# A change to a kernel

A Trainium2 kernel in raw Bass. Each change is traced through the code before it is run; then its result is given, and at the end why.

## The inputs

From the reference program:

~~~python
D_MODEL = 1024
BATCH = 1
SEQ = 512
DEPTH = 2
DEC_BATCH = 8
DEC_SEQ = 4
PAST_LEN = 2048
PAGE_SIZE = 128
N_EVEN = (DEPTH + 1) // 2
N_ODD = DEPTH // 2
EPS = 1e-6
D_FF = ((8 * D_MODEL // 3 + 255) // 256) * 256
POOL_WIDTH = D_MODEL // 4
POOL_WINDOWS = (2, 4, 8, 16)
POOL_GROUPS = len(POOL_WINDOWS)
POOL_GDIM = POOL_WIDTH // POOL_GROUPS
POOL_BUF = max(POOL_WINDOWS) - 1
ML_HEADS = 4
ML_WIDTH = D_MODEL - POOL_WIDTH
ML_DH = ML_WIDTH // ML_HEADS
ML_CHUNK = 64
FORGET_BIAS = 3.0
EVEN_IN = POOL_WIDTH + 4 * ML_WIDTH + 2 * ML_HEADS
NSA_HEADS = 12
HEAD_DIM = 64
NSA_WIDTH = NSA_HEADS * HEAD_DIM
KV_HEADS = 2
GQ = NSA_HEADS // KV_HEADS
KV_W = KV_HEADS * HEAD_DIM
CMP_STRIDE = 16
CMP_BLOCK = 2 * CMP_STRIDE
CMP_LEAD = CMP_BLOCK // CMP_STRIDE - 1
SEL_BLOCK = 64
RATIO = SEL_BLOCK // CMP_STRIDE
SEL_TOPN = 16
WINDOW = 512
Q_BLOCK = 64
CONV_CH = D_MODEL - NSA_WIDTH
CONV_K = 3
ODD_IN = NSA_WIDTH + 6 * KV_W + 3 * NSA_HEADS + 3 * CONV_CH
~~~

The reference program's inputs, by name, type and shape:

~~~text
x_prompt: float32 [1, 512, 1024]
x_sample: float32 [8, 4, 1024]
state_pool: float32 [1, 8, 15, 256]
state_mlstm_c: float32 [1, 8, 4, 192, 192]
state_mlstm_n: float32 [1, 8, 4, 192]
state_mlstm_m: float32 [1, 8, 4]
cache_nsa_kv: float32 [1, 160, 128, 4, 2, 64]
state_win_kv: float32 [1, 8, 512, 2, 2, 64]
state_conv: float32 [1, 8, 2, 256]
page_table: int32 [8, 16]
norm_g: float32 [2, 3, 1024]
final_g: float32 [1024]
w_ffn_in: float32 [2, 2, 1024, 5632]
w_ffn_out: float32 [2, 2, 2816, 1024]
w_in_even: float32 [1, 1024, 3336]
b_gate_even: float32 [1, 8]
w_pool: float32 [1, 4, 64, 64]
pool_scale: float32 [1, 256]
w_out_even: float32 [1, 1024, 1024]
w_in_odd: float32 [1, 1024, 2340]
cmp_pos_w: float32 [1, 2, 32]
cmp_w: float32 [1, 2, 64, 64]
cmp_b: float32 [1, 2, 64]
conv_w: float32 [1, 3, 256]
w_out_odd: float32 [1, 1024, 1024]
~~~

## The kernel

This version passes the check below. Parts that the changes do not touch are left out, as marked.

~~~python
from contextlib import ExitStack
import numpy as np
import concourse.bass as bass
from concourse import mybir
F32 = mybir.dt.float32
F32R = mybir.dt.float32r
I32 = mybir.dt.int32
ALU = mybir.AluOpType
ACT = mybir.ActivationFunctionType
AX = mybir.AxisListType
ds = bass.ds
D = 1024
NK = D // 128
SEQ = 512
# ... lines 15 to 17 left out
T = SEQ + TS
HALF = T // 2
SPLIT = SEQ - HALF
# ... lines 21 to 23 left out
DFF = 2816
NF = DFF // 128
# ... lines 26 to 29 left out
KTILES = 5
# ... lines 31 to 38 left out
STEPS_FFN = NF // 2 + 8
# ... lines 40 to 51 left out
def make_consts():
    parts, at = [], {}
    def put(name, a):
# ... lines 55 to 57 left out
        at[name] = (sum(x.shape[1] for x in parts), full.shape[1])
# ... lines 59 to 63 left out
    put("eps", np.full((128, 1), EPS))
    put("mean", np.full((128, 128), 1.0 / D))
# ... lines 66 to 106 left out
NCONST = CONSTS.shape[1]
# ... lines 108 to 120 left out
class Chain:
    def __init__(self, eng, sem):
        self.eng, self.sem, self.n, self.moving = eng, sem, 0, 0
    def after(self, ins):
        ins.then_inc(self.sem, 1)
        self.n += 1
        self.eng.wait_ge(self.sem, self.n + self.moving)
# ... lines 128 to 135 left out
def trunk(nc, x_prompt, x_sample, state_pool, state_mlstm_c, state_mlstm_n, state_mlstm_m,
          cache_nsa_kv, state_win_kv, state_conv, page_table,
          norm_g, final_g, w_ffn_in, w_ffn_out, w_in_even, b_gate_even, w_pool, pool_scale,
          w_out_even, w_in_odd, cmp_pos_w, cmp_w, cmp_b, conv_w, w_out_odd, consts,
# ... lines 140 to 142 left out
    with ctx:
# ... lines 144 to 146 left out
        def sem(name):
            return ctx.enter_context(nc.semaphore(name))
# ... lines 149 to 161 left out
        h_hi, h_lo = over("h_hi", "h", 0, [128, NK, T]), over("h_lo", "pages_t", 0, [128, NK, T])
        GC = 12
        g_hi = over("g_hi", "arena_t", 0, [128, GC, T])
        g_lo = over("g_lo", "arena_t", GC * T, [128, GC, T])
        w_split = over("w_split", "pages_t", NK * T, [128, 2, 2, 2048])
        h_raw = pages_t[:, NK * T + 8192:NK * T + 8192 + 4 * T].rearrange("p (i t) -> p i t", i=4)
        cst = sb("cst", [128, NCONST])
        vecs = sb("vecs", [128, 64])
        ns = sb("ns", [128, 5 * T])
        pt = sb("pt", [1, NB * NPG], I32)
        ps = ctx.enter_context(nc.psum_tensor("ps", [128, 8, 512], F32))
        def const(name, rows=128):
            a, n = CAT[name]
            return cst[0:rows, a:a + n]
        ident, ones = const("ident"), const("ones")
        gain = lambda r, c: vecs[:, 8 * r + c:8 * r + c + 1]
        V_POOL, V_CONV = 56, 58
# ... lines 179 to 196 stand in the diff
        down_free = sem("down_free")
        hraw_ready, hhi_ready = sem("hraw_ready"), sem("hhi_ready")
        y_flipped, y_copied, y_stored = sem("y_flipped"), sem("y_copied"), sem("y_stored")
        stored = sem("stored")
# ... lines 201 to 207 stand in the diff
        def use_step(pe, n, moved=0):
            pe.wait_ge(weights_in[n % 2], 32 * (n // 2 + 1) + moved)
        def slot(n, *shape):
            v = ring[:, n % 2, 0:int(np.prod(shape))]
            if len(shape) == 2:
                return v.rearrange("p (k n) -> p k n", k=shape[0])
            return v.rearrange("p (a k n) -> p a k n", a=shape[0], k=shape[1])
        def load(sp, n, out_in, moved=0, split=None):
            if split is None:
                sp.wait_ge(step_done, n - 1 + moved)
            elif n >= 2:
                sp.wait_ge(split_lo, split + moved)
# ... lines 220 to 222 left out
        PART = 38
        UP_AT, DOWN_AT = (0, 20), (12, 30)
        def part_views(n, m):
            u = m % 2
            if m < 12 or 20 <= m < 30:
                raw = slot(n, 2, NK, 256)[:, :, :, 128 * u:128 * u + 128]
                hl = [w_split[:, u, i, :].rearrange("p (a k n) -> p a k n", a=2, k=NK) for i in range(2)]
            else:
                k = PASSES[m >= 30][1]
# ... lines 232 to 237 stand in the diff
            after_mixer = f in (1, 3)
            def up(j, at, i4=0, j2=False):
                n = base + j
                v = slot(n, 2, NK, 256)
                load(sp, n, [(v[:, 0], w_in[:, :, ds(at, 256)]),
                             (v[:, 1], w_in[:, :, ds(at + DFF, 256)])],
                     i4, None if j2 else PART * f + 2 * j - 2)
            def down(j, p, at, i4):
                n = base + j
                k0, k = PASSES[p]
                v = slot(n, k, 256)
                load(sp, n, [(v[:, 0:6], w_out[:, k0:k0 + 6, ds(at, 256)]),
                             (v[:, 6:k], w_out[:, k0 + 6:k0 + k, ds(at, 256)])], i4, PART * f + 2 * j - 2)
            for j in range(2):
                up(j, 256 * j, 0, after_mixer)
            with sp.Fori(0, 2) as i:
                for u in range(2):
                    up(2 + u, i * 512 + 512 + 256 * u, i * 4)
            with sp.Fori(0, 2) as i:
                for u in range(2):
                    down(6 + u, 0, i * 512 + 256 * u, i * 4)
            with sp.Fori(0, 2) as i:
                for u in range(2):
                    up(10 + u, i * 512 + 1536 + 256 * u, i * 4)
            up(14, 2560)
            with sp.Fori(0, 2) as i:
                for u in range(2):
                    down(15 + u, 1, i * 512 + 256 * u, i * 4)
        def pe_ffn(pe, f, base):
            r = FFN_NORM[f]
            def product(b, w_hi, w_lo, x_hi, x_lo, first, last):
                for q, (w, v) in enumerate(((w_hi, x_hi), (w_hi, x_lo), (w_lo, x_hi))):
                    for s in range(2):
                        mm = pe.matmul(ps[:, b + s, 0:HALF], w, v[:, HALF * s:HALF * s + HALF],
                                       start=first and q == 0, stop=last and q == 2)
                return mm
            def up(m, i):
                u, c = m % 2, m if m < 12 else m - 8
# ... lines 276 to 286 stand in the diff
                k0, n = PASSES[p]
                _, hi, lo = part_views(base, m)
                pe.wait_ge(split_lo, PART * f + m + 1 + moved)
                c = m - DOWN_AT[p]
                pe.wait_ge(down_free, DOWN_BASE[r] + 10 * p + c + 1 + moved)
# ... lines 292 to 311 stand in the diff
                if p == 0:
                    with pe.Fori(0, 2) as i:
                        for j in range(4):
                            down(DOWN_AT[0] + j, 0, i * 4)
# ... lines 316 to 328 stand in the diff
            n = base + m // 2
            raw, hi, _ = part_views(n, m)
            act.wait_ge(weights_in[n % 2], 32 * (n // 2 + 1) + moved * 32)
            if PART * f + m >= 2:
                act.wait_ge(part_done, PART * f + m - 1 + moved * 4)
            act.copy(hi, raw).then_inc(split_hi, 1)
        def dve_split(dve, f, base, m, i=None):
            moved = 0 if i is None else i
            raw, hi, lo = part_views(base + m // 2, m)
            dve.wait_ge(split_hi, PART * f + m + 1 + moved * 4)
            dve.tensor_tensor(lo, raw, hi.bitcast(F32), ALU.subtract).then_inc(split_lo, 1)
        def dve_first_part(dve, f, base):
            raw, hi, _ = part_views(base, 0)
            dve.wait_ge(weights_in[base % 2], 32 * (base // 2 + 1))
            dve.tensor_copy(hi, raw).then_inc(split_hi, 1)
            dve_split(dve, f, base, 0)
# ... lines 345 to 353 stand in the diff
                    for j in range(4):
                        up(UP_AT[p] + j, i, None)
                for j in range(8, n):
                    up(UP_AT[p] + j, 0, None)
                for j in range(NK):
                    if p == 0 or j < 6:
# ... lines 360 to 377 stand in the diff
            for p, (k0, n) in enumerate(PASSES):
                with dve.Fori(0, 2) as i:
                    for j in range(4):
                        up(UP_AT[p] + j, p, i)
                for j in range(8, n):
                    up(UP_AT[p] + j, p, 0)
                    if j == n - 2:
                        dve.wait_ge(up_free, 24 * f + 2 + k0 + n - 1)
                        dve.sem_inc(down_free, 2)
# ... lines 387 to 396 stand in the diff
                    dve.wait_ge(step_done, base + per * (u + 1) + i * (2 * per))
                    for c in range(2):
                        xs = x[:, ds(i * 4 + 2 * u + c, 1)].rearrange("p a (s t) -> p (a s) t", s=2)
                        add = dve.scalar_tensor_tensor(out=xs, in0=banks(4 * u + 2 * c), scalar=scale,
                                                       in1=xs, op0=ALU.mult, op1=ALU.add)
# ... lines 402 to 487 stand in the diff
            k, m = in_.shape[0], int(np.prod(in_.shape[1:]))
            if k == 128 and m == 128:
# ... lines 490 to 498 stand in the diff
                    pe.wait_ge(x_copied, t - 1)
                    pe.wait_ge(x_taken, t - 1)
                for c in range(NK):
                    mm = flip(pe, ps[:, 2 * (t % 2) + c // 4, 128 * (c % 4):128 * (c % 4) + tok_tile(t)],
# ... lines 503 to 509 stand in the diff
            sp.dma_start(gain_rows[58:64, :], conv_w[0].rearrange("j (c p) -> (j c) p", p=128)).then_inc(inputs_in, 16)
            for t in range(4):
                sp.dma_start(xt[:, t, :], x_prompt[0, 128 * t:128 * t + 128, :]).then_inc(x_in[t], 16)
            sp.dma_start(xt[0:TS, 4, :], x_sample.rearrange("b t n -> (b t) n")).then_inc(x_in[4], 16)
# ... lines 514 to 526 stand in the diff
        def pe_final(pe):
            pe.wait_ge(h_ready, NK * 7)
            for t in range(KTILES):
                w = tok_tile(t)
                if t >= 2:
                    pe.wait_ge(y_copied, t - 1)
                for c in range(NK):
                    mm = flip(pe, ps[0:w, 4 + 2 * (t % 2) + c // 4, 128 * (c % 4):128 * (c % 4) + 128],
                              h[:, c, 128 * t:128 * t + w])
                mm.then_inc(y_flipped, 1)
        def act_final(act):
            for t in range(KTILES):
# ... lines 539 to 541 left out
                act.copy(yt[0:w, t, :].rearrange("p (b n) -> p b n", b=2), ps[0:w, b:b + 2, :]).then_inc(y_copied, 1)
# ... lines 543 to 545 left out
            act.wait_ge(y_stored, 16 * KTILES)
        A, G = Arena(arena_t, A_SIZE), Arena(pages_t, G_SIZE)
        qT, kT, ogT = A.take(6, T), A.take(6, T), A.take(6, T)
        vtok = A.take(KTILES, 768)
        acol, wkcol, dec_b = A.take(KTILES, H4), A.take(KTILES, H4), A.take(H4)
# ... lines 551 to 589 left out
        hot = lambda hd, n: const("onehot4", 4)[:, hd:hd + 1].broadcast_to([4, n])
# ... lines 591 to 596 left out
        esplit_hi, esplit_lo, epart_done, epart_out = (sem(n) for n in (
            "esplit_hi", "esplit_lo", "epart_done", "epart_out"))
# ... lines 599 to 621 left out
        def load_even(sp):
# ... lines 623 to 625 left out
            load(sp, n, [(v[:, :, 0:256], w[:, :, 0:256]), (v[:, :, 256:264], w[:, :, 3328:3336])], 0, PART - 2)
            for i in range(6):
                n = STEP_EVEN + 1 + i
                v = slot(n, NK, 512)
                if i == 0:
                    sp.wait_ge(split_lo, PART)
# ... lines 632 to 643 left out
            with sp.Fori(0, 2) as i:
# ... lines 645 to 659 left out
        def dve_even_first(dve):
            raw, hi, lo = even_part(0)
# ... lines 662 to 664 left out
            dve.tensor_copy(eight(hi[:, :, 0:32]), raws)
            dve.tensor_copy(hi[:, :, 32:36], raw[:, :, 4:8]).then_inc(esplit_hi, 1)
            dve.wait_ge(esplit_hi, 1)
            dve.tensor_tensor(eight(lo[:, :, 0:32]), raws, eight(hi[:, :, 0:32]).bitcast(F32), ALU.subtract)
            dve.tensor_tensor(lo[:, :, 32:36], raw[:, :, 4:8], hi[:, :, 32:36].bitcast(F32), ALU.subtract
                              ).then_inc(esplit_lo, 1)
        def act_even_split(act, m):
            n = STEP_EVEN + m // 2
            raw, hi, _ = even_part(m)
            act.wait_ge(weights_in[n % 2], 32 * (n // 2 + 1))
            if m >= 2:
                act.wait_ge(epart_done, m - 1)
            act.copy(hi, raw).then_inc(esplit_hi, 1)
        def dve_even_split(dve, m):
            raw, hi, lo = even_part(m)
            dve.wait_ge(esplit_hi, m + 1)
            dve.tensor_tensor(lo, raw, hi.bitcast(F32), ALU.subtract).then_inc(esplit_lo, 1)
        def pool_even(po, C):
            po.wait_ge(down_free, DOWN_BASE[1])
# ... lines 684 to 694 left out
            po.wait_ge(h_ready, NK * 2)
# ... lines 696 to 699 left out
            for e, a, b in ((uep, w2p, w4p), (ues, w2s, w4s)):
                v = lambda t, lo, hi: t[..., lo:hi]
# ... lines 702 to 716 left out
            for c in range(2):
                po.tensor_tensor(ms[:, c], ms[:, c], ues[:, c, :, 15:15 + NT], ALU.subtract).then_inc(mixed_ready, 1)
# ... lines 719 to 777 left out
        def pe_out(pe, q, base, u, i, rhs):
            n = base + u
            use_step(pe, n, i * 32)
            pe.wait_ge(down_free, DOWN_BASE[q] + u + 1 + i * 2)
# ... lines 782 to 788 left out
        def pe_even(pe):
            def chunk(m, c, rows_m):
                u = m % 2
                _, hi, lo = even_part(m)
                for k in range(NK):
                    if m == 0:
                        pe.wait_ge(h_ready, NK + k + 1)
# ... lines 796 to 822 left out
            def flip_gates():
# ... lines 824 to 833 left out
                flip(pe, ps[0:NB, 0, 64:68], drow[0:4, 96:104]).then_inc(cols_flip, 1)
# ... lines 835 to 858 left out
            pe.sem_inc(step_done, 7)
# ... lines 860 to 873 left out
        def pe_even_heads(pe):
# ... lines 875 to 905 left out
            def weigh(out, lhs, w):
                for j in range(4):
                    at = 128 * j
                    mm = pe.matmul(out[:, at:at + 128], lhs(j), w[:, at:at + 128], start=(j == 0), stop=True,
                                   skip_group_check=True)
                    if j < 3:
                        o, n = OFF[j]
                        pe.matmul(out[:, at + 128:SEQ], lhs(j), w[:, o:o + n], start=(j == 0), stop=False,
                                  skip_group_check=True)
# ... lines 915 to 1052 left out
        def act_even(act):
# ... lines 1054 to 1056 left out
            act.activation(g_l[0:4], g_e[0:4], ACT.Ln, bias=1.0).then_inc(gl_ready, 1)
            act_even_split(act, 2)
            act.wait_ge(epart_done, 2)
            for c in range(2):
                for s, lo, hi, at in ((0, 0, HALF, 0), (1, 0, SPLIT, HALF)):
                    act.copy(uep[:, c, 15 + at:15 + at + hi - lo], ps[:, 4 + 2 * c + s, lo:hi]).then_inc(u_ready, 1)
                last = ps[:, 5 + 2 * c, SPLIT:HALF]
                act.copy(u_last[:, c, :], last)
                act.copy(ues[:, c, :, 15:15 + NT], last.rearrange("p (b t) -> p b t", b=NB)).then_inc(u_ready, 1)
            act.sem_inc(epart_out, 1)
# ... lines 1067 to 1071 left out
            act.copy(u_rows[0:15, 0], ps[0:15, 5, 0:256]).then_inc(rows_ready, 1)
            act.copy(u_rows[0:TS, 1], ps[0:TS, 6, 0:256]).then_inc(rows_ready, 1)
# ... lines 1074 to 1130 left out
            for hd in range(H4):
# ... lines 1132 to 1137 left out
                act.copy(c_new_p[hd % 2][0:EC + 1], ps[0:EC + 1, 7, 0:2 * DH]).then_inc(cp_ready, 1)
            act.wait_ge(kflip_done, 7)
            act.copy(ktokd[:, 0:512], ps[:, 0, :]).then_inc(ktok_ready, 1)
            act.copy(ktokd[:, 512:768], ps[:, 1, 0:256]).then_inc(ktok_ready, 1)
# ... lines 1142 to 1158 left out
            for n in range(NB * H4):
# ... lines 1160 to 1162 left out
                act.copy(cT[n % 8][0:EC], ps[0:EC, n % 2, 0:2 * DH].rearrange("p (d e) -> p d e", d=2)).then_inc(cT_ready, 1)
                if n == 23:
                    act.wait_ge(cq_done, 4)
                    act.copy(y_tok[0], ps[:, 7, 0:2 * DH]).then_inc(dact_ready, 1)
            act.wait_ge(cq_done, 8)
            act.copy(y_tok[1], ps[:, 2, 0:2 * DH]).then_inc(dact_ready, 1)
        def dve_even(dve, C):
            dve.wait_ge(epart_done, 1)
            dve.wait_ge(ein, 64)
            dve.tensor_scalar(halves(g_i[0:4]), banks(0, 4), b_i[0:4], None, ALU.add).then_inc(gf_ready, 1)
            C.after(dve.tensor_copy(halves(g_f[0:4]), ps[32:36, 0:2, 0:HALF]))
            dve.tensor_scalar(g_f[0:4], g_f[0:4], b_f[0:4], None, ALU.add).then_inc(gf_ready, 1)
# ... lines 1175 to 1202 left out
            dve.tensor_tensor(drow[0:4, 96:104], m0[0:4], Ms[:, :, 3], ALU.subtract).then_inc(gate_rows, 1)
            dve.tensor_scalar(g_wk[0:4, 0:SEQ], g_a[0:4, 0:SEQ], M[:, SEQ - 1:SEQ], None, ALU.subtract).then_inc(gate_rows, 1)
            dve.tensor_tensor(g_wk[0:4, SEQ:T].rearrange("p (b t) -> p b t", b=NB), as_,
                              Ms[:, :, 3].unsqueeze(2).broadcast_to([4, NB, NT]), ALU.subtract).then_inc(gate_rows, 1)
# ... lines 1207 to 1217 left out
            dve.tensor_tensor(wkb[0:TS], wkcol[0:TS, 4].unsqueeze(2).broadcast_to([TS, H4, NB]),
                              const("of_batch", TS).unsqueeze(1).broadcast_to([TS, H4, NB]), ALU.mult).then_inc(cols_ready, 1)
# ... lines 1220 to 1237 left out
            def weighted(hd):
                w = wt[hd % 2]
                dve.wait_ge(w_ready, 4 * hd + 4)
                for b, lo, n in ((0, 0, 512), (1, 512, 512), (2, 1024, 256)):
                    dve.wait_ge(s_done, 3 * hd + b + 1)
                    dve.tensor_tensor(w[:, lo:lo + n], w[:, lo:lo + n], ps[:, b, 0:n], ALU.mult).then_inc(sT_ready, 1)
# ... lines 1244 to 1286 left out
            for n in range(NB * H4):
# ... lines 1288 to 1291 left out
                dve.scalar_tensor_tensor(out=c, in0=c, scalar=dec_s[0:EC, hd, b:b + 1], in1=ps[0:EC, 3 + b % 4, 0:2 * DH],
                                         op0=ALU.mult, op1=ALU.add).then_inc(cn_ready, 1)
            dve.wait_ge(dd_done, 3)
            for hd in range(H4):
                dve.scalar_tensor_tensor(out=nS[0:NB, hd], in0=nS[0:NB, hd], scalar=dec_b[0:NB, hd:hd + 1],
                                         in1=ps[0:NB, hd // 2, DH * (hd % 2):DH * (hd % 2) + DH],
                                         op0=ALU.mult, op1=ALU.add).then_inc(ddve_ready, 1)
# ... lines 1299 to 1302 left out
            dve.sem_inc(down_free, 2)
# ... lines 1304 to 1325 left out
        bias = ns[:, 0:4 * SEQ].rearrange("p (u g k) -> p u g k", u=2, g=2)
# ... lines 1327 to 1407 left out
        def pool_odd(po, C):
            po.wait_ge(h_ready, NK * 5)
# ... lines 1410 to 1414 left out
            for kv in range(2):
                for c in range(9):
                    lo, hi = max(0, 16 * (c - 1)), min(128, 16 * (c - 1) + 32)
                    j = lo - 16 * (c - 1)
                    po.dma_start(cmp_a[lo:hi, kv, c:c + 1],
                                 cmp_pos_w[0, kv, j:j + hi - lo].rearrange("(j o) -> j o", o=1)).then_inc(cm_in, 16)
# ... lines 1421 to 1479 left out
        def pool_queries(po):
# ... lines 1481 to 1488 left out
            def cmp_shift(p):
                po.wait_ge(cs_stats, 2 * p + 1)
                po.tensor_tensor(blocks(p), blocks(p), wide(mc[:, p % 2]), ALU.subtract).then_inc(cs_pool, 1)
# ... lines 1492 to 1545 left out
        def compress(pe, b, at, src, rows_pages, kv, cols):
            pe.matmul(ps[:, b, at:at + cols], ident, zeros[:, 0:cols], start=True, stop=False, skip_group_check=True)
            for p in range(rows_pages):
                lo = 1 if p == 0 else 0
                hi = 8 if p == rows_pages - 1 else 9
# ... lines 1551 to 1554 left out
        def pe_odd(pe):
            pe.wait_ge(h_ready, NK * 5)
# ... lines 1557 to 1585 left out
            for p in range(GQ):
# ... lines 1587 to 1599 left out
                if p % 3 == 2:
                    pe.sem_inc(step_done, 1)
# ... lines 1602 to 1727 left out
        def pe_pair(pe, i, last=False):
# ... lines 1729 to 1771 left out
            pe.matmul(ps[:, 4, 128:128 + NCS], const("same_query"), pcS[:, 0:NCS], start=True, stop=True).then_inc(imp_done, 1)
# ... lines 1773 to 1782 left out
            flip(pe, ps[0:NCS, 5, 0:128], pcS[:, 0:NCS]).then_inc(tp_done, 1)
# ... lines 1784 to 1803 left out
        def act_odd(act):
            for u in range(2):
                act.wait_ge(step_done, STEP_ODD + u + 1)
                for t in range(KTILES):
                    r = tok_tile(t)
                    act.copy(kvtok[0:r, t, 384 * u:384 * u + 384], ps[0:r, (5 * u + t) % 8, 0:384]).then_inc(kv_ready, 1)
# ... lines 1810 to 1812 left out
            for c in range(2):
                act.copy(halves(bgT[:, c]), banks(2 * c)).then_inc(bg_ready, 1)
            act.wait_ge(cg_done, 1)
            for c in range(2):
                act.copy(halves(cgT[:, c]), banks(4 + 2 * c)).then_inc(cg_ready, 1)
            s = HD ** -0.5
            for p in range(GQ):
                b = 4 + 2 * (p % 2)
                act.wait_ge(q_done, p + 1)
                act.mul(qTp[:, p, 0:HALF], ps[:, b, 0:HALF], -s).then_inc(q_ready, 1)
                act.mul(qTp[:, p, HALF:SEQ], ps[:, b + 1, 0:SPLIT], -s).then_inc(q_ready, 1)
                if p == 0:
                    act.wait_ge(zeroed, 8)
                for g in range(2):
                    r = slice(64 * g, 64 * g + 64)
                    act.mul(qB[r, :, 32 * g + 4 * p:32 * g + 4 * p + NT],
                            ps[r, b + 1, SPLIT:HALF].rearrange("p (b t) -> p b t", b=NB), s).then_inc(q_ready, 1)
            act.wait_ge(ktf_done, 1)
            for kt, b in ((ktS, 4), (ktW, 6)):
                act.copy(kt[:, 0:SEQ], ps[:, b, :]).then_inc(kt_ready, 1)
                act.copy(kt[:, SEQ:T], ps[:, b + 1, 0:TS]).then_inc(kt_ready, 1)
            act.wait_ge(prefix_flip, 2)
            act.copy(cvs[:, :, :, 0:2], ps[:, 0, 0:4 * NB].rearrange("p (c b j) -> p c b j", c=2, b=NB)).then_inc(prefix_ready, 1)
# ... lines 1836 to 1840 left out
            act.copy(c_rows[0:2, 0], ps[0:2, 4, 0:256]).then_inc(rows_ready, 1)
            act.copy(c_rows[0:2 * NB, 1], ps[0:2 * NB, 5, 0:256]).then_inc(rows_ready, 1)
            act.wait_ge(kc_done, 1)
            act.wait_ge(cm_in, 16 * 27)
            act.activation(kcT_p, ps[:, 2, 0:32], ACT.Identity, bias=k_bias).then_inc(kc_ready, 1)
# ... lines 1846 to 1850 left out
        def act_queries(act):
# ... lines 1852 to 1858 left out
            for s in range(NU + 5):
# ... lines 1860 to 1862 left out
                if s >= 4 and s - 4 < NU:
# ... lines 1864 to 1867 left out
                    act.copy(probT[s % 2][:, 0, 0:n], ps[:, 4, 0:n]).then_inc(pt_act, 1)
# ... lines 1869 to 1872 left out
                if k == 3 and p < GQ:
                    act.wait_ge(cs_flip, p + 1)
                    act.copy(ptC[:, p % 2], ps[:, 6 + p % 2, 256:512]).then_inc(ptc_ready, 1)
                if k == 4 and p >= 1:
                    act.wait_ge(pv_done, 8 * p)
                    act.copy(oT[:, p - 1, 0:SEQ], ps[:, 6 + (p - 1) % 2, :]).then_inc(o_ready, 1)
        def act_pre(act, i):
            act.wait_ge(sums_done, i + 1)
            act.copy(pre_k.rearrange("p a b n -> p (a b n)"), ps[:, 0, :]).then_inc(sums_ready, 1)
            act.wait_ge(pre_done, i + 2)
            act.copy(preS.rearrange("p a n -> p (a n)"), ps[:, 1, :]).then_inc(pre_ready, 1)
        def act_pair(act, i, last=False):
            act.wait_ge(kc_done, i + 2)
            act.activation(kcS.rearrange("p b n -> p (b n)"), ps[:, 2, 0:256], ACT.Identity, bias=k_bias).then_inc(kc_ready, 1)
            for c in range(5):
# ... lines 1888 to 1891 left out
                act.copy(ktc[c % 2], ps[:, b:b + 2, :]).then_inc(ktc_ready, 1)
# ... lines 1893 to 1896 left out
            for k, (s, m) in enumerate(((sW, 2), (sS, 1))):
                act.wait_ge(negs_ready, i * 2 + k + 1)
                act.activation(s, s, ACT.Exp, bias=mx[:, m:m + 1], accum_out=rs[:, m:m + 1]).then_inc(exps_ready, 1)
# ... lines 1900 to 1902 left out
            for b in range(3):
                act.copy(pT[:, 4 * b:4 * b + 4].rearrange("p t q -> p (t q)"), ps[:, b, :]).then_inc(pTa_ready, 1)
        def dve_odd(dve, C):
            dve.wait_ge(step_done, STEP_ODD + 4)
            dve.wait_ge(cg_ready, 2)
            for c in range(2):
# ... lines 1909 to 1911 left out
                C.after(dve.tensor_tensor(cvs[:, c, :, 2:2 + NT], cgT[:, c, SEQ:T].rearrange("p (b t) -> p b t", b=NB),
                                          ps[:, 2 * c + 1, SPLIT:HALF].rearrange("p (b t) -> p b t", b=NB), ALU.mult))
# ... lines 1914 to 1916 left out
            dve.tensor_tensor(vc_p, ps[:, 3, 0:128], v_bias, ALU.add).then_inc(vc_ready, 1)
# ... lines 1918 to 1921 left out
            dve.sem_inc(pair_free, 1)
            per = 28
            with dve.Fori(0, NB // 2) as i:
                C.loop(i, per, lambda: dve_pair(dve, C, i))
            C.skip(per * (NB // 2 - 1))
            dve.sem_inc(down_free, 2)
            dve_add(dve, 4, STEP_OOUT, 1, 1.0)
        def dve_queries(dve, C):
            ns_ = const("neg_slope")
            slope = lambda p, g: ns_[:, GQ * g + p:GQ * g + p + 1]
            gates = lambda t: t.rearrange("p t (g i a) -> p t g i a", g=2, i=GQ)
            def biases(p):
                for g in range(2):
                    C.after(dve.tensor_scalar(bias[:, p % 2, g], const("dist"), slope(p, g), -1.0, ALU.mult, ALU.mult))
            def scores(s):
# ... lines 1937 to 1941 left out
                for g in range(2):
                    dve.tensor_tensor_reduce(out=prob[s % 6][:, g, 0:n], in0=bias[:, p % 2, g, SEQ - n:SEQ],
                                             in1=ps[:, 2 * (s % 2) + g, 0:n], scale=1.0, scalar=3e38,
                                             op0=ALU.add, op1=ALU.min, accum_out=mn[:, s % 6, g:g + 1]
# ... lines 1946 to 1954 left out
            def cmp_max(p):
                dve.wait_ge(cs_done, 2 * p + 2)
                for g in range(2):
                    at = slice(128 * g, 128 * g + 128)
                    C.after(dve.scalar_tensor_tensor(out=sc_p[:, p % 2, at], in0=const("dist_cmp"), scalar=slope(p, g),
                                                     in1=ps[:, 6 + p % 2, at], op0=ALU.mult, op1=ALU.subtract))
                C.after(dve.tensor_reduce(mc[:, p % 2], sc_p[:, p % 2].rearrange("p (j n) -> p j n", n=32), AX.X, ALU.max))
                dve.tensor_scalar(mc[:, p % 2], mc[:, p % 2], -1e20, None, ALU.max).then_inc(cs_stats, 1)
            def cmp_coef(p):
                c = cc[:, p % 2]
                dve.wait_ge(cs_exp, p + 1)
                C.after(dve.tensor_reduce(c, sc_p[:, p % 2].rearrange("p (j n) -> p j n", n=32), AX.X, ALU.add))
# ... lines 1967 to 1990 left out
        def dve_pair(dve, C, i):
            nsr = const("neg_slope_row")
            dve.tensor_scalar(qP, qB[:, ds(i * 2, 2)], 1.0, None, ALU.mult).then_inc(qP_ready, 1)
            dve.tensor_scalar(eP[0:TS], const("row_token", TS)[:, ds(i * 128, 128)], 1.0, None, ALU.mult).then_inc(qP_ready, 1)
            dve.wait_ge(kc_done, i + 2)
            dve.tensor_tensor(vcS[0:NCS], ps[0:NCS, 3, 0:256].rearrange("p (b n) -> p b n", b=2),
                              v_bias[0:NCS].unsqueeze(1).broadcast_to([NCS, 2, 128]), ALU.add).then_inc(vc_ready, 1)
            pc = pcS[:, 0:NCS]
            dve.wait_ge(scs_done, i + 1)
            C.after(dve.scalar_tensor_tensor(out=pc, in0=const("dist_cmp_s")[:, 0:NCS], scalar=nsr, in1=ps[:, 4, 0:NCS],
                                             op0=ALU.mult, op1=ALU.add))
            C.after(dve.tensor_reduce(mx[:, 0:1], pc, AX.X, ALU.max))
            dve.tensor_scalar(mx[:, 0:1], mx[:, 0:1], -1e20, -1.0, ALU.max, ALU.mult).then_inc(negc_ready, 1)
            def evacuate(c):
                dve.wait_ge(sk_done, i * 5 + c + 1)
                b = ps[:, 2 + c % 2, :]
                if c < 4:
                    e = dve.scalar_tensor_tensor(
                        out=sS[:, 512 * c:512 * c + 512].rearrange("p (b k) -> p b k", b=8),
                        in0=const("dist_blk").unsqueeze(1).broadcast_to([128, 8, 64]), scalar=nsr,
                        in1=b.rearrange("p (b k) -> p b k", b=8), op0=ALU.mult, op1=ALU.add)
                else:
                    e = dve.scalar_tensor_tensor(out=sW[:, 0:512], in0=const("dist_win"), scalar=nsr, in1=b,
                                                 op0=ALU.mult, op1=ALU.add)
# ... lines 2015 to 2024 left out
            dn = const("dist_new")[:, ds(i * TS, TS)]
            dve.sem_inc(waited, 1)
            for s, at, b in ((sS, PAST, 0), (sW, 512, TS)):
                C.after(dve.scalar_tensor_tensor(out=s[:, at:at + TS], in0=dn, scalar=nsr, in1=ps[:, 5, b:b + TS],
                                                 op0=ALU.mult, op1=ALU.add))
            C.after(dve.tensor_tensor(g36, ps[:, 5, 64:64 + 3 * NH].rearrange("p (h c) -> p h c", c=3),
                                      const("row_head").unsqueeze(2).broadcast_to([128, NH, 3]), ALU.mult))
            C.after(dve.tensor_reduce(gs, g36.rearrange("p h c -> p c h"), AX.X, ALU.add))
# ... lines 2033 to 2038 left out
            C.after(dve.tensor_reduce(score[:, 0:NBLK - 1], four[:, 0:NBLK - 1], AX.X, ALU.add))
            C.after(dve.tensor_tensor(score[:, 0:NBLK - 1], score[:, 0:NBLK - 1], four[:, 1:NBLK, 0], ALU.add))
            C.after(dve.memset(score[:, 0:1], 1e30))
            C.after(dve.memset(score[:, NBLK - 2:NBLK], 1e30))
            for src, dst in ((score, score2), (score2, score)):
                dve.sem_inc(waited, 1)
                C.after(dve.max(top8, src))
                dve.sem_inc(waited, 1)
                C.after(dve.match_replace(dst, top8, src, -3e38))
            C.after(dve.tensor_scalar(score2, score, -1e38, -1e30, ALU.is_gt, ALU.mult))
            C.after(dve.tensor_tensor(blk_add, score2, const("blk_base"), ALU.add))
            sb_ = sS[:, 0:PAST].rearrange("p (b k) -> p b k", k=64)
            C.after(dve.tensor_tensor(sb_, sb_, blk_add[:, 0:NBLK - 1].unsqueeze(2).broadcast_to([128, NBLK - 1, 64]), ALU.add))
# ... lines 2052 to 2064 left out
            C.after(dve.scalar_tensor_tensor(out=o_s, in0=ps[:, 6, 128:256], scalar=gs[:, 1:2], in1=o_s,
                                             op0=ALU.mult, op1=ALU.add))
            dve.scalar_tensor_tensor(out=o_s, in0=ps[:, 6, 256:384], scalar=gs[:, 2:3], in1=o_s,
                                     op0=ALU.mult, op1=ALU.add).then_inc(os_ready, 1)
# ... lines 2069 to 2075 left out
            dve.sem_inc(pair_free, 1)
        block = ctx.enter_context(nc.Block())
        @block.sync
        def _(sp):
            sp_load(sp)
            load_ffn(sp, 0, 0)
            load_even(sp)
            sp.wait_ge(cp_stored, 32 * H4)
            load_ffn(sp, 1, STEP_FFN1)
            load_ffn(sp, 2, STEP_FFN2)
            load_odd(sp)
            load_ffn(sp, 3, STEP_FFN3)
# ... lines 2088 to 2099 stand in the diff
            pe_norm(pe, 0)
            pe_ffn(pe, 0, 0)
            pe_norm(pe, 1)
            pe_even(pe)
            pe_norm(pe, 2)
            pe_ffn(pe, 1, STEP_FFN1)
            pe_norm(pe, 3)
            pe_ffn(pe, 2, STEP_FFN2)
            pe_norm(pe, 4)
# ... lines 2109 to 2154 left out
def kernel(**inputs):
# ... lines 2156 to 2161 left out
    for name in _INS + ["consts"]:
        a = CONSTS if name == "consts" else _np.ascontiguousarray(inputs[name])
# ... lines 2164 to 2170 left out
~~~

## The check

Each version is built for the chip and then run in the instruction-level simulator with its race detector on. The run must end, and the outputs must be finite and agree with the reference within bounds. A version can fail by a data race, a semaphore race, a deadlock, NaN or inf, wrong values, a read of memory that it has not written, or a refusal by the build. The simulator fills memory that was never written with NaN and refuses most reads of bytes that still belong to an earlier tile.

## Change 1, to the kernel above

~~~diff
--- before.py
+++ after.py
@@ -179,18 +179,19 @@
         sq = [ns[:, i * T:(i + 1) * T] for i in (0, 1)]
         sil = [ns[:, i * T:(i + 1) * T] for i in (2, 3)]
         rinv = ns[:, 4 * T:5 * T]
+        sq_sum = h_raw[:, 3]
         def halves(ap):
             return ap.rearrange("p (s t) -> p s t", s=2)
         def banks(b, rows=128):
             return ps[0:rows, b:b + 2, 0:HALF]
-        consts_in, inputs_in = sem("consts_in"), sem("inputs_in")
+        inputs_in = sem("inputs_in")
         x_in = [sem(f"x_in_{t}") for t in range(KTILES)]
         weights_in = [sem("weights_in_0"), sem("weights_in_1")]
         step_done = sem("step_done")
-        vecs_flip, vecs_ready = sem("vecs_flip"), sem("vecs_ready")
+        vecs_ready = sem("vecs_ready")
         x_flipped, x_copied, x_taken = sem("x_flipped"), sem("x_copied"), sem("x_taken")
         sq_ready, sq_used = sem("sq_ready"), sem("sq_used")
-        rms_ready, rinv_ready, h_ready = sem("rms_ready"), sem("rinv_ready"), sem("h_ready")
+        acc_ready, rms_ready, rinv_ready, h_ready = sem("acc_ready"), sem("rms_ready"), sem("rinv_ready"), sem("h_ready")
         split_hi, split_lo = sem("split_hi"), sem("split_lo")
         part_done = sem("part_done")
         sil_ready, up_free, gated_ready = sem("sil_ready"), sem("up_free"), sem("gated_ready")
@@ -201,7 +202,7 @@
         vchain = sem("vchain")
         scratch_stored = sem("scratch_stored")
         n_stored = [0]
-        ghi_ready = sem("ghi_ready")
+        ghi_ready, scaled_ready = sem("ghi_ready"), sem("scaled_ready")
         DOWN_BASE = [0, 20, 26, 46, 66, 72, 92]
         FFN_NORM = (0, 2, 3, 5)
         SPLIT_NORM = (0, 1, 2, 3, 5)
@@ -232,6 +233,10 @@
                 raw = slot(n, k, 256)[:, :, 128 * u:128 * u + 128]
                 hl = [w_split[:, u, i, 0:128 * k].rearrange("p (k n) -> p k n", k=k) for i in range(2)]
             return raw, hl[0], hl[1]
+        def up_bank(m):
+            return 4 * (1 - m % 2) if m < 12 else 4 * (m % 2)
+        def down_bank(c, p):
+            return 2 * (c % 2) + (4, 0)[p]
         def load_ffn(sp, f, base):
             w_in = w_ffn_in[f // 2, f % 2].rearrange("(k p) n -> p k n", p=128)
             w_out = w_ffn_out[f // 2, f % 2].rearrange("(k p) n -> p k n", p=128)
@@ -276,11 +281,15 @@
                 _, hi, lo = part_views(base, m)
                 pe.wait_ge(split_lo, PART * f + m + 1 + i * 4)
                 pe.wait_ge(up_free, 24 * f + c + 1 + i * 4)
+                if m == 1:
+                    pe.wait_ge(rms_ready, r + 1)
                 for k in range(NK):
                     if m == 0:
                         pe.wait_ge(h_ready, NK * r + k + 1)
+                        if k == 6:
+                            pe_mean(pe, r)
                     for ab in range(2):
-                        mm = product(4 * u + 2 * ab, hi[:, ab, k], lo[:, ab, k], h_hi[:, k], h_lo[:, k],
+                        mm = product(up_bank(m) + 2 * ab, hi[:, ab, k], lo[:, ab, k], h_hi[:, k], h_lo[:, k],
                                      k == 0, k == NK - 1)
                 mm.then_inc(part_done, 1)
             def down(m, p, moved):
@@ -292,20 +301,20 @@
                 for k in range(n):
                     if c == 0 and k == n - 1:
                         pe.wait_ge(gated_ready, 24 * f + 2 + k0 + n)
-                    mm = product(2 * (c % 2), hi[:, k], lo[:, k], g_hi[:, k], g_lo[:, k], k == 0, k == n - 1)
+                    mm = product(down_bank(c, p), hi[:, k], lo[:, k], g_hi[:, k], g_lo[:, k], k == 0, k == n - 1)
                 mm.then_inc(part_done, 1)
-            def mean(c, moved):
-                pe.wait_ge(sq_ready, NK * (r + 1) + c + 1 + moved)
-                for s in range(2):
-                    mm = pe.matmul(ps[:, 6 + s, 0:HALF], const("mean"), sq[c % 2][:, HALF * s:HALF * s + HALF],
-                                   start=(c == 0), stop=(c == NK - 1), skip_group_check=True)
-                mm.then_inc(sq_used, 1)
             for p, (k0, n) in enumerate(PASSES):
                 if p == 1:
                     pe.wait_ge(down_free, DOWN_BASE[r] + 10)
-                with pe.Fori(0, n // 4) as i:
-                    for j in range(4):
-                        up(UP_AT[p] + j, i)
+                    with pe.Fori(0, n // 4) as i:
+                        for j in range(4):
+                            up(UP_AT[p] + j, i)
+                else:
+                    for m in range(4):
+                        up(m, 0)
+                    with pe.Fori(1, n // 4) as i:
+                        for j in range(4):
+                            up(4 + j, i - 1)
                 for m in range(n // 4 * 4, n):
                     up(UP_AT[p] + m, 0)
                 pe.wait_ge(gated_ready, 24 * f + 1 + k0 + n)
@@ -316,13 +325,9 @@
                     continue
                 down(DOWN_AT[1], 1, 0)
                 down(DOWN_AT[1] + 1, 1, 0)
-                pe.wait_ge(up_free, 24 * f + 24)
-                mean(0, 0)
                 with pe.Fori(0, 3) as i:
                     for j in range(2):
                         down(DOWN_AT[1] + 2 + j, 1, i * 2)
-                        mean(1 + j, i * 2)
-                mean(7, 0)
             pe.sem_inc(step_done, STEPS_FFN)
         def act_split(act, f, base, m, i=None):
             moved = 0 if i is None else i
@@ -345,9 +350,8 @@
         def act_ffn(act, f, base):
             def up(m, i, nxt):
                 u, c = m % 2, m if m < 12 else m - 8
-                act.wait_ge(part_done, PART * f + m + 1 + i * 4)
-                act.wait_ge(gated_ready, 24 * f + c + 1 + i * 4)
-                act.activation(halves(sil[u]), banks(4 * u), ACT.Silu).then_inc(sil_ready, 1)
+                act.wait_ge(scaled_ready, NF * f + c + 1 + i * 4)
+                act.activation(sil[u], sil[u], ACT.Silu).then_inc(sil_ready, 1)
                 act_split(act, f, base, m + 2, i)
             for p, (k0, n) in enumerate(PASSES):
                 with act.Fori(0, 2) as i:
@@ -360,18 +364,25 @@
                         act_split(act, f, base, DOWN_AT[p] + j + 2)
                     if p == 1:
                         act.wait_ge(down_free, DOWN_BASE[FFN_NORM[f]] + 13 + j)
+                        if f == 1:
+                            act_hi(act, 3, j)
                         square(act, FFN_NORM[f] + 1, j)
         def dve_ffn(dve, f, base):
             r = FFN_NORM[f]
             def up(m, p, i):
                 u, c = m % 2, m if m < 12 else m - 8
                 at = i * 4 + (c - PASSES[p][0])
+                b = up_bank(m)
+                dve.wait_ge(part_done, PART * f + m + 1 + i * 4)
+                dve.tensor_tensor(halves(sil[u]), banks(b), halves(rinv), ALU.mult).then_inc(scaled_ready, 1)
                 dve.wait_ge(sil_ready, NF * f + c + 1 + i * 4)
-                dve.tensor_tensor(halves(sil[u]), halves(sil[u]), banks(4 * u + 2), ALU.mult).then_inc(up_free, 1)
+                dve.tensor_tensor(halves(sil[u]), halves(sil[u]), banks(b + 2), ALU.mult).then_inc(up_free, 1)
                 hi = g_hi[:, ds(at, 1)].rearrange("p a t -> p (a t)")
                 dve.wait_ge(up_free, 24 * f + c + 3 + i * 4)
+                dve.tensor_tensor(sil[u], sil[u], rinv, ALU.mult).then_inc(ghi_ready, 1)
+                dve.wait_ge(ghi_ready, 2 * (NF * f + c) + 1 + i * 8)
                 dve.tensor_scalar(hi, sil[u], 1.0, None, ALU.mult).then_inc(ghi_ready, 1)
-                dve.wait_ge(ghi_ready, NF * f + c + 1 + i * 4)
+                dve.wait_ge(ghi_ready, 2 * (NF * f + c) + 2 + i * 8)
                 dve.tensor_tensor(g_lo[:, ds(at, 1)].rearrange("p a t -> p (a t)"), sil[u], hi.bitcast(F32),
                                   ALU.subtract).then_inc(gated_ready, 1)
                 dve_split(dve, f, base, m + 2, i)
@@ -387,10 +398,14 @@
                 for c in range(NK):
                     m = DOWN_AT[p] + c
                     dve.wait_ge(part_done, PART * f + m + 1)
-                    dve.scalar_tensor_tensor(out=halves(x[:, c]), in0=banks(2 * (c % 2)), scalar=0.5,
+                    dve.scalar_tensor_tensor(out=halves(x[:, c]), in0=banks(down_bank(c, p)), scalar=0.5,
                                              in1=halves(x[:, c]), op0=ALU.mult, op1=ALU.add).then_inc(down_free, 1)
+                    if p == 1 and f == 1:
+                        dve_raw(dve, 3, c)
                     if p == 0 or c < 6:
                         dve_split(dve, f, base, m + 2)
+                    if p == 1 and f == 1:
+                        dve_lo(dve, 3, c)
         def dve_add(dve, q, base, per, scale):
             with dve.Fori(0, 2) as i:
                 for u in range(2):
@@ -402,86 +417,104 @@
                     add.then_inc(down_free, 1)
         FFN_STEP = (0, STEP_FFN1, STEP_FFN2, STEP_FFN3)
         AFTER_FFN = (1, 3, 4, 6)
+        ADDS = [6 if r in AFTER_FFN else 5 for r in range(7)]
+        ADDS_AT = [sum(ADDS[:r]) for r in range(7)]
+        MEAN_BANK = [0 if r in FFN_NORM else 6 for r in range(7)]
         def square(act, r, c):
             if c >= 2:
-                act.wait_ge(sq_used, NK * r + c - 1)
+                act.wait_ge(acc_ready, ADDS_AT[r] + min(max(1, c - 2), ADDS[r]))
             act.activation(sq[c % 2], x[:, c, :], ACT.Square).then_inc(sq_ready, 1)
+        def pool_squares(po, r):
+            for c in range(1, ADDS[r] + 1):
+                po.wait_ge(sq_ready, NK * r + c + 1)
+                if c > 1:
+                    po.wait_ge(acc_ready, ADDS_AT[r] + c - 1)
+                po.tensor_tensor(sq_sum, sq[0] if c == 1 else sq_sum, sq[c % 2], ALU.add).then_inc(acc_ready, 1)
+        def pe_mean(pe, r):
+            n, b = ADDS[r], MEAN_BANK[r]
+            if r > 0:
+                pe.wait_ge(down_free, DOWN_BASE[r])
+            pe.wait_ge(acc_ready, ADDS_AT[r] + n)
+            for c in range(n, NK):
+                v = sq_sum if c == n else sq[c % 2]
+                if c > n:
+                    pe.wait_ge(sq_ready, NK * r + c + 1)
+                for s in range(2):
+                    mm = pe.matmul(ps[:, b + s, 0:HALF], const("mean"), v[:, HALF * s:HALF * s + HALF],
+                                   start=(c == n), stop=(c == NK - 1), skip_group_check=True)
+            mm.then_inc(sq_used, 1)
+        def act_hi(act, r, c):
+            act.wait_ge(hraw_ready, NK * SPLIT_NORM.index(r) + c + 1)
+            act.copy(h_hi[:, c], h_raw[:, c % 3]).then_inc(hhi_ready, 1)
+        def dve_raw(dve, r, c):
+            if c >= 3:
+                dve.wait_ge(h_ready, NK * r + c - 2)
+            dve.tensor_scalar(h_raw[:, c % 3], x[:, c, :], gain(r, c), None, ALU.mult).then_inc(hraw_ready, 1)
+        def dve_lo(dve, r, c):
+            dve.wait_ge(hhi_ready, NK * SPLIT_NORM.index(r) + c + 1)
+            dve.tensor_tensor(h_lo[:, c], h_raw[:, c % 3], h_hi[:, c].bitcast(F32), ALU.subtract).then_inc(h_ready, 1)
         def act_norm(act, r):
             if r == 0:
                 act.wait_ge(x_copied, KTILES)
                 act.wait_ge(x_taken, KTILES)
             if r not in AFTER_FFN:
-                if r > 0:
-                    act.wait_ge(down_free, DOWN_BASE[r])
                 for c in range(NK):
+                    if r > 0:
+                        act.wait_ge(down_free, DOWN_BASE[r] - 3 + c // 2)
+                    act_hi(act, r, c)
                     square(act, r, c)
-            act.wait_ge(sq_used, NK * (r + 1))
-            act.activation(halves(rinv), banks(6 if r in AFTER_FFN else 0), ACT.Sqrt, bias=const("eps")).then_inc(rms_ready, 1)
-            if r in SPLIT_NORM:
-                q = SPLIT_NORM.index(r)
-                for c in range(NK):
-                    act.wait_ge(hraw_ready, NK * q + c + 1)
-                    act.copy(h_hi[:, c], h_raw[:, c % 4]).then_inc(hhi_ready, 1)
-            if r == 1:
-                act.wait_ge(esplit_hi, 1)
-                act_even_split(act, 1)
             if r in FFN_NORM:
                 f = FFN_NORM.index(r)
                 act.wait_ge(split_hi, PART * f + 1)
                 act_split(act, f, FFN_STEP[f], 1)
+            act.wait_ge(sq_used, r + 1)
+            act.activation(halves(rinv), banks(MEAN_BANK[r]), ACT.Sqrt, bias=const("eps")).then_inc(rms_ready, 1)
+            if r == 1:
+                for c in range(NK):
+                    act_hi(act, r, c)
+                act.wait_ge(esplit_hi, 1)
+                act_even_split(act, 1)
         def pe_norm(pe, r):
-            if r in AFTER_FFN:
-                return
-            if r > 0:
-                pe.wait_ge(down_free, DOWN_BASE[r])
-            else:
-                pe.wait_ge(x_copied, KTILES)
-                pe.wait_ge(x_taken, KTILES)
-            for c in range(NK):
-                pe.wait_ge(sq_ready, NK * r + c + 1)
-                for s in range(2):
-                    mm = pe.matmul(ps[:, s, 0:HALF], const("mean"), sq[c % 2][:, HALF * s:HALF * s + HALF],
-                                   start=(c == 0), stop=(c == NK - 1))
-                mm.then_inc(sq_used, 1)
+            if r not in FFN_NORM:
+                pe_mean(pe, r)
         def dve_norm(dve, r):
             if r in FFN_NORM:
                 f = FFN_NORM.index(r)
                 if r > 0:
                     dve.wait_ge(down_free, DOWN_BASE[r])
                     dve.wait_ge(scratch_stored, (f + 1) // 2)
+                dve.sem_inc(up_free, 2)
+                dve.sem_inc(gated_ready, 2)
                 dve_first_part(dve, f, FFN_STEP[f])
+                if r == 0:
+                    dve.wait_ge(vecs_ready, 1)
+                if r != 3:
+                    for c in range(NK + 1):
+                        if c < NK:
+                            dve_raw(dve, r, c)
+                        if c >= 1:
+                            dve_lo(dve, r, c - 1)
+                dve_split(dve, f, FFN_STEP[f], 1)
             if r == 1:
                 dve.wait_ge(down_free, DOWN_BASE[r])
                 dve_even_first(dve)
             dve.wait_ge(rms_ready, r + 1)
-            if r in FFN_NORM:
-                dve.sem_inc(up_free, 2)
-                dve.sem_inc(gated_ready, 2)
-            if r == 0:
-                dve.wait_ge(vecs_ready, 1)
             dve.reciprocal(rinv, rinv).then_inc(rinv_ready, 1)
             dve.wait_ge(rinv_ready, r + 1)
-            if r not in SPLIT_NORM:
+            if r in (4, 6):
                 for c in range(NK):
                     dve.scalar_tensor_tensor(out=h[:, c, :], in0=x[:, c, :], scalar=gain(r, c), in1=rinv,
                                              op0=ALU.mult, op1=ALU.mult).then_inc(h_ready, 1)
-                return
-            q = SPLIT_NORM.index(r)
-            for c in range(NK + 2):
-                if c < NK:
-                    if c >= 4:
-                        dve.wait_ge(h_ready, NK * r + c - 3)
-                    dve.scalar_tensor_tensor(out=h_raw[:, c % 4], in0=x[:, c, :], scalar=gain(r, c), in1=rinv,
-                                             op0=ALU.mult, op1=ALU.mult).then_inc(hraw_ready, 1)
-                if c >= 2:
-                    dve.wait_ge(hhi_ready, NK * q + c - 1)
-                    dve.tensor_tensor(h_lo[:, c - 2], h_raw[:, (c - 2) % 4], h_hi[:, c - 2].bitcast(F32),
-                                      ALU.subtract).then_inc(h_ready, 1)
             if r == 1:
+                for c in range(NK + 1):
+                    if c < NK:
+                        if c >= 3:
+                            dve.wait_ge(h_ready, NK * r + c - 2)
+                        dve.scalar_tensor_tensor(out=h_raw[:, c % 3], in0=x[:, c, :], scalar=gain(r, c), in1=rinv,
+                                                 op0=ALU.mult, op1=ALU.mult).then_inc(hraw_ready, 1)
+                    if c >= 1:
+                        dve_lo(dve, r, c - 1)
                 dve_even_split(dve, 1)
-                return
-            f = FFN_NORM.index(r)
-            dve_split(dve, f, FFN_STEP[f], 1)
         xt = arena_t[:, 0:KTILES * D].rearrange("p (t n) -> p t n", t=KTILES)
         gain_rows = pages_t[0:64, G_SIZE - 128:G_SIZE]
         def flip(pe, out, in_):
@@ -490,9 +523,8 @@
                 return pe.transpose(out, in_, ident)
             return pe.matmul(out, in_, ident[0:k, 0:k], start=True, stop=True)
         def pe_load(pe):
-            pe.wait_ge(consts_in, 16)
-            pe.wait_ge(inputs_in, 64)
-            flip(pe, ps[:, 7, 0:64], gain_rows[0:64, :]).then_inc(vecs_flip, 1)
+            pe.wait_ge(inputs_in, 80)
+            flip(pe, ps[:, 7, 0:64], gain_rows[0:64, :]).then_inc(x_flipped, 1)
             for t in range(KTILES):
                 pe.wait_ge(x_in[t], 16)
                 if t >= 2:
@@ -503,7 +535,7 @@
                               xt[0:tok_tile(t), t, 128 * c:128 * c + 128])
                 mm.then_inc(x_flipped, 1)
         def sp_load(sp):
-            sp.dma_start(cst[:, :], consts).then_inc(consts_in, 16)
+            sp.dma_start(cst[:, :], consts).then_inc(inputs_in, 16)
             sp.dma_start(gain_rows[0:48, :], norm_g.rearrange("l s (c p) -> (l s c) p", p=128)).then_inc(inputs_in, 16)
             sp.dma_start(gain_rows[48:56, :], final_g.rearrange("(c p) -> c p", p=128)).then_inc(inputs_in, 16)
             sp.dma_start(gain_rows[56:58, :], pool_scale[0].rearrange("(c p) -> c p", p=128)).then_inc(inputs_in, 16)
@@ -514,13 +546,13 @@
         def copy_x(eng, copy, lo, done):
             for t in range(KTILES):
                 w = tok_tile(t)
-                eng.wait_ge(x_flipped, t + 1)
+                eng.wait_ge(x_flipped, t + 2)
                 copy(x[:, lo:lo + 4, 128 * t:128 * t + w],
                      ps[:, 2 * (t % 2) + lo // 4, :].rearrange("p (c t) -> p c t", c=4)[:, :, 0:w]).then_inc(done, 1)
         def act_load(act):
             copy_x(act, act.copy, 0, x_copied)
         def dve_load(dve):
-            dve.wait_ge(vecs_flip, 1)
+            dve.wait_ge(x_flipped, 1)
             dve.tensor_copy(vecs[:, :], ps[:, 7, 0:64]).then_inc(vecs_ready, 1)
             copy_x(dve, dve.tensor_copy, 4, x_taken)
         yt = xt
@@ -2088,12 +2120,18 @@
         @block.gpsimd
         def _(po):
             C = Chain(po, gchain)
+            pool_squares(po, 0)
+            pool_squares(po, 1)
             pool_even(po, C)
             po.wait_ge(stored, 16 * n_stored[0])
             po.sem_inc(scratch_stored, 1)
+            for r in (2, 3, 4):
+                pool_squares(po, r)
             pool_odd(po, C)
             po.wait_ge(stored, 16 * n_stored[0])
             po.sem_inc(scratch_stored, 1)
+            pool_squares(po, 5)
+            pool_squares(po, 6)
         @block.tensor
         def _(pe):
             pe_load(pe)
~~~

### Trace

1. The hunks, in order.
- Names: `sq_sum = h_raw[:, 3]` (SBUF in `pages_t`). `consts_in` and `vecs_flip` go; `acc_ready` and `scaled_ready` come.
- `up_bank` and `down_bank` choose the PSUM banks.
- `pe_ffn`: the mean is taken inside part 0, part 1 waits `rms_ready`, the first Fori is peeled, and the old per-chunk mean goes.
- `act_ffn`/`dve_ffn`: DVE scales by `rinv` before and after Silu; `ghi_ready` counts twice per part; f=1 prepares norm 3 during its down parts.
- Norms: Pool sums the squares; `h_raw` rotates over 3 slots; raw h is made without `rinv` for r in 0, 2, 3, 5.
- Load: `inputs_in` 80, and `x_flipped` shifted by one.
- The Pool block gains `pool_squares`.

2. Loading. Five DMAs increment `inputs_in` (the constants and four gain pieces), so 5*16=80 is the full count. The gain flip takes `x_flipped` to 1, and tile t takes it to t+2. `copy_x` waits for t+2 and DVE's vecs copy waits for 1. These counts agree.

3. Squares, r=0, ADDS=5. Act squares chunks 0 and 1, and Pool add 1 waits `sq_ready` 2. Chunk 2 and chunk 3 wait acc 1, chunk 4 acc 2, chunk 5 acc 3, chunk 6 acc 4 and chunk 7 acc 5. Each wait covers the Pool read of the slot being overwritten: chunk 6 overwrites chunk 4's slot, which add 4 read. PE then reads `sq_sum`, chunk 6 in `sq[0]` and chunk 7 in `sq[1]`, the last two under `sq_ready` waits. With ADDS=6, chunk 7 waits for acc 5, which read chunk 5, and PE takes the sum and `sq[1]`. Between norms, Act waits `sq_used` r+1 before its next square, so Pool's next write of `sq_sum` follows PE's read. All operands are SBUF, so Pool may read them.

4. Does the mean inside part 0 deadlock? PE stops at k=6 for `h_ready` 7 and then `acc_ready`. Act interleaves `act_hi` and `square`, needing only DVE's raws and Pool. DVE needs `hhi_ready` from Act, and its part 1 split needs Act's `act_split(...,1)`, issued before Act's `sq_used` wait. PE part 1 waits `rms_ready`, which Act gives after `sq_used`. There is no cycle.

5. Banks. Part 0 uses 4..7 and the mean uses 0..1. Part 1 goes to 0..3 after `rms_ready`, so after Act's Sqrt read. In pass 0, part 10 is on 4..7 and part 11 on 0..3. `down_free` +2 comes after part 10's up_free, and down p=0 uses 4 and 6. In pass 1, part 20 is on 0..3 and part 28 on 0..3, released before down p=1 on 0 and 2. The `down_free` +10 wait orders pass 1 behind all the adds of pass 0. The collision rule of the Trainium skill's PSUM page is kept here.

6. `dve_ffn.up`. DVE waits `part_done`, writes `sil[u]` and increments `scaled_ready`. Act waits NF*f+c+1 and writes in place. DVE waits `sil_ready`. The `ghi_ready` waits are 2(NF*f+c)+1 and +2, with 8 per trip of four parts; for c=0 they are 1 and 2, for c=4 with i=1 they are 9 and 10. The counts are right. The scaled product takes one PSUM input, and so does the gate product. Algebraically silu(a*rinv)*b*rinv equals the old result.

7. Norm 3 inside f=1. For chunk j Act splits part j+2, waits `down_free` 26+13+j, then calls `act_hi`. DVE increments `down_free` (26+12+j+1), writes raw, splits and calls lo. The split needs only Act's earlier `act_split`, so it proceeds. Up parts have all been consumed before `h_hi` is rewritten.

8. Out-projection, r=2. `DOWN_BASE[2]-3 = 23` equals 20+2+1, the first add of chunks 0 and 1; chunks 6 and 7 wait 26. The values fit. But Pool's first write of `sq_sum` can now come while later out-projection steps run. Whether the G arena holds a live tile at those columns is in omitted lines, so nothing is concluded there.

9. Who orders DVE's first read of x at r=0? The earlier `dve_norm(0)` read x after `rms_ready`, which followed squares that Act issued after `x_copied` and `x_taken` reached 5. Now DVE's order is sem_incs, `dve_first_part`, `dve.wait_ge(vecs_ready, 1)`, then `dve_raw(dve, 0, 0)`, which reads `x[:, 0, :]`, all 544 columns. Chunks 0..3 are written by ACT: `copy_x(act, act.copy, 0, x_copied)`.

10. The waits DVE has by then are these. `x_flipped` reached 6 for its own tile 4 copy. PE's tile 4 flip waited `x_copied` 3, so ACT's tiles 0..2 are ordered. ACT's tile 3 (columns 384..511) and tile 4 (512..543) are not. `weights_in[0]` at 32 comes from SP DMAs; step 0 has n<2, so `load` has no `split_lo` wait there, and SP does not wait for ACT. `split_hi` 1 and `vecs_ready` 1 are DVE's own. `dve_raw` waits only for c>=3. So no printed wait in DVE's path names `x_copied`.

11. Does a later wait close it? DVE runs raw 0, raw 1, then lo 0, which waits `hhi_ready` 1 from Act, issued after Act's `x_copied` wait. Raw 2 onward is therefore ordered, including DVE's own chunks 4..7. Raw 0 and raw 1 stay unordered against ACT's copies of tiles 3 and 4. The overview page of the Trainium skill says engines are independent and meet only through semaphores. The large weight load may make the copies finish first in time, but that is no order. The vector block's body is left out; no printed line of `dve_load` or `dve_norm` supplies the wait.

12. Weighing. Sums, banks and counts hold. The fault met first is DVE's read of `x[:, 0]` and `x[:, 1]` against ACT's writes of token tiles 3 and 4, at the very start. A detector that goes by order should report a data race. The remaining doubts are whether the hidden block has a wait and whether the detector judges only real overlap. The overlap of `sq_sum` with the G arena ranks second and would be the same kind.

Verdict before the run: it fails with a data race (chance of passing: 24 in 100).

### Result

The version failed with a data race.

~~~text
RaceCondition: Single-core race (core 0)
READ(x) without proper synchronization with prior op WRITE(x) which is Activation instruction #4, but this READ is only synchronized with Activation instructions through #3.
Prior Instruction I-17287 : ACT TensorCopy wait:S[x_flipped]>=5 out=[dt.float32@x_set+384:[[4352, 128], [544, 4], [1, 128]]] in=[dt.float32@ps_set+1024:[[4096, 128], [1, 512]]]  update:S[x_copied]++1
Current Instruction I-19063 : DVE TensorScalarPtr wait:S[vecs_ready]>=1 out=[dt.float32@pages_t_set+12544:[[16384, 128], [1, 544]]] in=[dt.float32@x_set:[[4352, 128], [1, 544]], dt.float32@vecs_set:[[64, 128], [1, 1]]] op0=AluOpType.mult reverse0=False op1=AluOpType.bypass reverse1=False apply_transpose=False is_tensor_scalar_addr=False is_scalar_tensor_tensor=False is_tensor_tensor_scan=False negate_second_output=False  update:S[hraw_ready]++1
~~~

## Trying a fix

Steps 9 to 11 found it: I-19063 is raw 0, and I-17287, Activation #4, is tile 3's copy to `x_set+384`. DVE needs `x_copied` 5, which also covers tile 4 and raw 1. Same slip: `dve_raw(dve, 3, c)` reads DVE's fresh add; it needs `down_free` 39+c.

~~~diff
--- before.py
+++ after.py
@@ -402,4 +402,5 @@
                                              in1=halves(x[:, c]), op0=ALU.mult, op1=ALU.add).then_inc(down_free, 1)
                     if p == 1 and f == 1:
+                        dve.wait_ge(down_free, DOWN_BASE[r] + 13 + c)
                         dve_raw(dve, 3, c)
                     if p == 0 or c < 6:
@@ -489,4 +490,5 @@
                 if r == 0:
                     dve.wait_ge(vecs_ready, 1)
+                    dve.wait_ge(x_copied, KTILES)
                 if r != 3:
                     for c in range(NK + 1):
~~~

`x_copied` reaches 5 from ACT's load copies alone, and ACT issues them before any wait on norm results, so no cycle arises. In f=1 the add of chunk c brings `down_free` to 26+10+2+c+1 = 39+c, the count that Act already uses. DVE thus waits only on its own issued work. The remaining risk is a second fault in left-out lines, chiefly Pool's `sq_sum` against arena G around `pool_even` and `pool_odd`. Chance of passing: 77 in 100.

The patched version passed the check.

The run confirms that the two added waits together pass the check; neither was tried alone, so the `down_free` wait is not proven necessary by a run, and the patched version was not run on a chip. By the code, the patch cures the reported race and keeps the whole change. Raw 0 now waits for ACT's last copy, and each norm 3 raw for its own add. The wait on `x_copied` could also stand before `dve.wait_ge(vecs_ready, 1)`.

## Why change 1 failed

The deciding rule is in the Trainium skill's overview page: engines run independently and meet only through semaphores. Before the change `dve.wait_ge(rms_ready, r + 1)` protected the first reads of `x`, because it stood behind squares that Act issued only after `x_copied` and `x_taken` had reached 5.

A chip has no order here either, so chunks 0 and 1 could be read stale; whether the timing ever allows it is not run. The second hazard, which no message showed, has its rule on the skill's VectorE page: stale same-engine reads were measured without a wait.

The trace in hindsight. The verdict before the run was right, by the real cause. Steps 9 to 11 decided it, and the message confirms them.

Step 8 has one false sentence: Pool's first write of `sq_sum` at r=2 cannot come while later out-projection steps run. It waits `sq_ready` from Act's squares, each of which stands behind `act_hi(act, r, c)`; that waits `hraw_ready`, which DVE gives only after `dve.wait_ge(down_free, DOWN_BASE[r])`, here 26, the full count of the adds. Step 12 repeats this overlap as its second suspect.

Step 7 is incomplete: it follows "writes raw" without asking whether DVE's `scalar_tensor_tensor` into `x[:, c]` has completed. The patched version adds that wait, for exactly the value which that add brings.

Step 11 rested on the left-out vector block; the result settles that no wait stood there, and that the detector goes by order. Which tiles of the G arena lie at the columns of `sq_sum` stands in left-out lines; the patched version leaves that code unchanged, and the check finds no fault in it.

To carry over. When work is moved ahead of a semaphore wait, list every producer which that wait ordered indirectly, including another engine's last tile copies, and the moved read's own predecessor on the same VectorE queue.
